# A change to a kernel

A Trainium2 kernel in Tile for eight cores. Each change is traced through the code before it is run; then its result is given, and at the end why.

## The inputs

From the reference program:

~~~python
D_MODEL = 2048
BATCH = 1
SEQ = 512
DEPTH = 1
D_MIX = D_MODEL
NSA_HEADS = 16
NSA_KV_GROUPS = 4
NSA_REP = NSA_HEADS // NSA_KV_GROUPS
HEAD_DIM = 64
NSA_WIDTH = NSA_HEADS * HEAD_DIM
GMLP_WIDTH = D_MIX - NSA_WIDTH
GMLP_GROUPS = 8
GMLP_GROUP_DIM = GMLP_WIDTH // GMLP_GROUPS
GMLP_CHUNK = 128
CMP_BLOCK = 32
CMP_STRIDE = 16
CMP_HIDDEN = 256
SEL_BLOCK = 64
SEL_TOPK = 16
WINDOW = 512
Q_BLOCK = 128
N_BRANCH = 3
Q_COLS = NSA_WIDTH
KV_COLS = NSA_KV_GROUPS * HEAD_DIM
GATE_COLS = NSA_HEADS * N_BRANCH
IN_COLS = Q_COLS + 6 * KV_COLS + GATE_COLS + 2 * GMLP_WIDTH
D_FF = 5632
CONV_WIDTH = 3
NORM_EPS = 1e-6
LN_EPS = 1e-5
NEG_BIG = -1e30
SEL_BIG = 1e9
kernel_name = "hybrid_nsa_gmlp_convffn"
_drawn_inputs = setup_float32
def setup_float32(seed: int = 0) -> dict:
    key = jax.random.key(0)
    ks = jax.random.split(key, 18)
    f32 = jnp.float32
    nrm = lambda k, shape, s: jax.random.normal(k, shape, f32) * s
    return {
        "x": nrm(ks[0], (BATCH, SEQ, D_MODEL), 1.0),
        "attn_norm_w": 1.0 + nrm(ks[1], (D_MODEL,), 0.02),
        "w_in": nrm(ks[2], (D_MODEL, IN_COLS), D_MODEL ** -0.5),
        "q_norm_w": 1.0 + nrm(ks[3], (HEAD_DIM,), 0.02),
        "k_norm_w": 1.0 + nrm(ks[4], (N_BRANCH, HEAD_DIM), 0.02),
        "cmp_pos": nrm(ks[5], (2, CMP_BLOCK, HEAD_DIM), 0.1),
        "cmp_w1": nrm(ks[6], (2, CMP_BLOCK * HEAD_DIM, CMP_HIDDEN), (CMP_BLOCK * HEAD_DIM) ** -0.5),
        "cmp_w2": nrm(ks[7], (2, CMP_HIDDEN, HEAD_DIM), CMP_HIDDEN ** -0.5),
        "gmlp_ln_w": 1.0 + nrm(ks[8], (GMLP_WIDTH,), 0.02),
        "gmlp_ln_b": nrm(ks[9], (GMLP_WIDTH,), 0.02),
        "spatial_w": nrm(ks[10], (GMLP_GROUPS, GMLP_CHUNK, GMLP_CHUNK), 0.5 * GMLP_CHUNK ** -0.5),
        "spatial_b": 1.0 + nrm(ks[11], (GMLP_GROUPS, GMLP_CHUNK), 0.1),
        "w_out": nrm(ks[12], (D_MIX, D_MODEL), D_MIX ** -0.5),
        "ffn_norm_w": 1.0 + nrm(ks[13], (D_MODEL,), 0.02),
        "w_up": nrm(ks[14], (D_MODEL, 2 * D_FF), D_MODEL ** -0.5),
        "conv_w": nrm(ks[15], (CONV_WIDTH, 2 * D_FF), CONV_WIDTH ** -0.5),
        "conv_b": nrm(ks[16], (2 * D_FF,), 0.02),
        "w_down": nrm(ks[17], (D_FF, D_MODEL), D_FF ** -0.5),
    }
def setup_float32(seed=0):
    import zlib
    import numpy as np
    out = dict(_drawn_inputs(seed))
    spreads = {}
    factors = {'attn_norm_w': 4.316,
     'q_norm_w': 8.0,
     'k_norm_w': 8.0,
     'gmlp_ln_w': 8.0,
     'gmlp_ln_b': 8.0,
     'ffn_norm_w': 4.065,
     'conv_b': 4.262}
    for name, (base, spread) in spreads.items():
        noise = np.random.default_rng([zlib.crc32(name.encode()), seed]).standard_normal(out[name].shape)
        drawn = base * np.exp(spread * noise) if base else spread * noise
        out[name] = jnp.asarray(drawn.astype(out[name].dtype))
    for name, factor in factors.items():
        out[name] = (out[name] * factor).astype(out[name].dtype)
    return out
def setup_inputs():
    return {k: jnp.asarray(v).astype(jnp.bfloat16) for k, v in setup_float32(0).items()}
~~~

## The kernel

This version passes the check below. Parts that the changes do not touch are left out, as marked.

~~~python
import numpy as np
import concourse.bass as bass
from concourse import mybir
AF = mybir.ActivationFunctionType
ALU = mybir.AluOpType
AX = mybir.AxisListType
BF = mybir.dt.bfloat16
F16 = mybir.dt.float16
F32 = mybir.dt.float32
EIGHT = ("core_a", "core_b", "hbm")
NEG = -1e30
def input_shard_spec():
    return {
        "w_out": (None, EIGHT),
        "w_down": (None, EIGHT),
        "spatial_w": (EIGHT, None, None),
        "spatial_b": (EIGHT, None),
        "gmlp_ln_w": (EIGHT,),
        "gmlp_ln_b": (EIGHT,),
        "ffn_norm_w": (EIGHT,),
    }
def _consts():
# ... lines 23 to 25 left out
    ident = np.eye(128, dtype=np.float32)
# ... lines 27 to 35 left out
    cb = np.concatenate([ident, mask_t, tri, tc_, mct], axis=1).astype(bf)
# ... lines 37 to 45 left out
    krows = np.concatenate([ks, kw, kc], axis=1).astype(np.float16)
    sl = (2.0 ** (-0.5 * np.arange(1, 17))).astype(np.float32)
    s1 = sl.astype(np.float16)
    s2 = (sl - s1.astype(np.float32)).astype(np.float16)
    qrows = np.repeat(np.stack([s1, s2], 1)[:, :, None], 512, axis=2)
    qrows = qrows.reshape(32, 512).astype(np.float16)
    par = np.stack([np.full((2, 128), v) for v in ([[0], [1]], [[1], [0]])]).astype(bf)
    return par, cb, ident.astype(np.float16), ident, krows, qrows
def kernel(tc, ins, outs):
    nc = tc.nc
    V, S, G, PE, SP = nc.vector, nc.scalar, nc.gpsimd, nc.tensor, nc.sync
# ... lines 57 to 62 left out
    ):
        def T(pool, shape, dt, name, **kw):
            return pool.tile(shape, dt, name=name, **kw)
        def PA(shape, dt=F32, tag="A"):
            ctr[0] += 1
            n = int(np.prod(shape[1:])) * (4 if dt == F32 else 2)
            tot = 512 if dt == F32 else 1024
            t = ps.tile([128, tot], dt, name=f"ps{ctr[0]}", tag=tag)
            v = t[:, : int(np.prod(shape[1:]))]
            if len(shape) == 3:
                v = v.rearrange("p (a b) -> p a b", a=shape[1])
            return v
        def W(shape, dt, name, bufs=2, pool=None):
            ctr[0] += 1
            return (pool or wk).tile(shape, dt, name=f"{name}_{ctr[0]}", tag=name, bufs=bufs)
# ... lines 78 to 80 left out
        x1g = [T(per, [128, 8, 2, 256], BF, f"x1g{h}") for h in range(2)]
# ... lines 82 to 87 left out
        kvg = [ag0f[:, h * 2048 : h * 2048 + 2048].rearrange("p (r c) -> p r c", r=8) for h in range(2)]
# ... lines 89 to 93 left out
        shared = [mix] + x1g + [lng] + ssg + [ag0t] + ag1t + [ag2t]
        wo = T(per, [128, 16, 256], BF, "wo")
        wu1 = T(per, [128, 16, 768], BF, "wu1")
        cb = T(per, [128, 1408], BF, "cb")
        id16 = T(per, [128, 128], F16, "id16")
        id32 = T(per, [128, 128], F32, "id32")
        ones32 = T(per, [128, 128], F32, "ones32")
        onesb = T(per, [128, 2], BF, "onesb")
        half_neg = T(per, [128, 8], F32, "half_neg")
        vr1 = T(per, [128, 128], BF, "vr1")
        vr2 = T(per, [128, 128], BF, "vr2")
        vc1 = T(per, [128, 64], F32, "vc1")
        vc2 = T(per, [128, 64], F32, "vc2")
        identb, mask_t = cb[:, 0:128], cb[:, 128:256]
        trim, tcm, mct = cb[:, 256:768], cb[:, 768:896], cb[:, 896:1408]
        x = ins["x"]
        win = ins["w_in"].rearrange("(k p) n -> p k n", p=128)
        pid = SP.partition_id()
        grp = pid // 2
        c_par, c_b, c_i16, c_i32, c_kr, c_qr = _consts()
        d_par = nc.inline_tensor(c_par.reshape(4, 128))
        d_b = nc.inline_tensor(c_b)
        d_i16 = nc.inline_tensor(c_i16)
        d_i32 = nc.inline_tensor(c_i32)
        d_kr = nc.inline_tensor(c_kr)
        d_qr = nc.inline_tensor(c_qr)
        par = pid % 2
        vslot = (V.partition_id() // 2) * 2
        early_cm = tc.sbuf_pool(name="early", bufs=1)
        early = early_cm.__enter__()
        wi = T(early, [128, 16, 582], BF, "wi")
        w1 = T(early, [128, 16, 256], BF, "w1")
        xT = T(early, [128, 16, 512], F16, "xT")
        wu1f = wu1[:].rearrange("p k c -> p (k c)")
        xb = [None] * 4
        def load_x(b):
            xb[b] = wu1f[:, b * 2048 : (b + 1) * 2048]
            SP.dma_start(out=xb[b], in_=x[0, b * 128 : (b + 1) * 128, :])
        S.dma_start(out=id16[:], in_=d_i16[:, :])
        S.dma_start(out=vr1[0:16, :], in_=ins["attn_norm_w"].rearrange("(r c) -> r c", c=128))
        V.memset(half_neg[:], -0.5)
        def ld(dst, src):
            SP.dma_start(out=dst, in_=src)
        def wi_load(lo, off, n):
            ld(wi[:, :, lo : lo + n], win[:, :, bass.ds(off, n)])
        QA = T(wk, [128, 2, 512], F16, "QA")
        QB = T(wk, [128, 2, 512], F16, "QB")
        KS = T(wk, [128, 512], F16, "KS")
        KW = T(wk, [128, 512], F16, "KW")
        KC = T(wk, [128, 128], F16, "KC")
        w2 = T(wk, [128, 2, 64], BF, "w2")
        spw = T(wk, [128, 128], BF, "spw")
        lnb_bc = T(wk, [128, 128], BF, "lnb_bc")
        sb_bc = T(wk, [128, 128], BF, "sb_bc")
        xs = T(per, [128, 4, 256], BF, "xs")
        for b in range(4):
            load_x(b)
        wi_load(128, grp * 64 + par * 256 + 1536, 64)
        wi_load(192, grp * 64 + par * 256 + 2048, 64)
        ld(vr1[16:32, :], ins["cmp_pos"].rearrange("i (c l) d -> (i c) (l d)", l=2)[bass.ds(par * 16, 16), :])
        for i in range(2):
            cs = slice(64 * i, 64 * i + 64)
            ld(vr1[32:33, cs], ins["q_norm_w"].rearrange("(o d) -> o d", o=1))
            ld(vr1[33:34, cs], ins["k_norm_w"][1 + i : 2 + i, :])
            ld(vr1[34:35, cs], ins["k_norm_w"][0:1, :])
        ld(vr1[35:36, :], ins["gmlp_ln_w"].rearrange("(o d) -> o d", o=1))
        ld(vr1[36:38, :], d_par[bass.ds(par * 2, 2), :])
        wi_load(0, pid * 128, 128)
        wi_load(256, pid * 6 + 2560, 6)
        wi_load(262, grp * 64 + par * 256 + 1024, 64)
        ld(w1[:], ins["cmp_w1"].rearrange("i (c p) n -> p i c n", p=128)[:, bass.ds(par, 1)])
        ld(w2[:], ins["cmp_w2"].rearrange("i (c p) n -> p i c n", p=128)[:, bass.ds(par, 1)])
        wi_load(454, pid * 128 + 3632, 128)
        ld(KS[64:128, :], d_kr[:, 0:512])
        ld(KW[0:64, :], d_kr[:, 512:1024])
        ld(KC[64:128, :], d_kr[:, 1024:1152])
        V.memset(QA[64:128], 0.0)
        V.memset(QB[0:64], 0.0)
        V.memset(KC[0:64, :], 0.0)
        for i in range(2):
            ld(QA[67:69, i], d_qr[bass.ds(pid * 4 + 2 * i, 2), :])
            ld(QB[3:5, i], d_qr[bass.ds(pid * 4 + 2 * i, 2), :])
        ld(cb[:], d_b[:, :])
        wi_load(326, pid * 128 + 2608, 128)
        V.memset(ones32[:], 1.0)
        V.memset(onesb[:], 1.0)
        ld(spw[:], ins["spatial_w"][0])
        ld(lnb_bc[:], ins["gmlp_ln_b"][:].partition_broadcast(128))
        ld(sb_bc[:], ins["spatial_b"].rearrange("o d -> (o d)").partition_broadcast(128))
        scr = T(per, [128, 64], BF, "scr")
        ntok = [0]
        last = []
        def bulk(dst, src):
            if len(last) >= 2:
                prev = last.pop(0)
                ld(scr[0:1, ntok[0] : ntok[0] + 1], prev)
                ntok[0] += 1
            ld(dst, src)
            d2 = dst[0:1]
            while len(d2.shape) > 2:
                d2 = d2[:, 0]
            last.append(d2[:, 0:1])
        ld(xs[:], x[0].rearrange("(b p) n -> p b n", p=128)[:, :, bass.ds(pid * 256, 256)])
        wor = ins["w_out"].rearrange("(k p) n -> p k n", p=128)
        for q in (2, 3, 0, 1):
            bulk(wo[:, q * 4 : q * 4 + 4], wor[:, q * 4 : q * 4 + 4])
        wup = ins["w_up"].rearrange("(k p) n -> p k n", p=128)
        def late_small():
            for w in range(4):
                src = ins["conv_w"][w] if w < 3 else ins["conv_b"]
                for half in range(2):
                    a = src[bass.ds(pid * 704 + 5632 * half, 640)].rearrange("(r c) -> r c", c=128)
                    ld(vr2[w * 11 + half * 5 : w * 11 + half * 5 + 5, :], a)
                    a = src[bass.ds(pid * 704 + 5632 * half + 640, 64)].rearrange("(o c) -> o c", o=1)
                    ld(vr2[w * 11 + 10 : w * 11 + 11, 64 * half : 64 * half + 64], a)
            ld(vr2[44:46, :], ins["ffn_norm_w"].rearrange("(r c) -> r c", c=128))
            ld(id32[:], d_i32[:, :])
        cc_cm = tc.collective(
            replica_groups=[list(range(8))], shared_outs=[t[:] for t in shared], sems=24
        )
        cc = cc_cm.__enter__()
        sem = iter(cc.sems)
        def bcast(dst, src, pat):
            s = next(sem)
            inc = cc.remote_dma_broadcast_einops(dst, src, remote_sem=s, repeat=pat)
            return lambda: cc.wait_inc(s, inc, acquire=[dst])
        def rows_to_cols(vr, vc, n):
            p_ = PA([128, 128], BF, tag="B")
            PE.transpose(p_[:, 0:n], vr[0:n, :], identb[0:n, 0:n])
            V.tensor_copy(vc[:, 0:n], p_[:, 0:n])
        def rsqrt(dst, ss, scale, eps, n, name):
            m_ = W([128, 8], F32, "rs_" + name)
            V.tensor_scalar(m_[:, 0:n], ss, scale, eps, ALU.mult, ALU.add)
            G.tensor_tensor(dst, m_[:, 0:n], half_neg[:, 0:n], ALU.pow)
        anw = T(per, [128, 16], F32, "anw")
        pan = PA([128, 16], F32, tag="B")
        PE.matmul(pan[:, 0:16], vr1[0:16, :], id16[0:16, 0:16], start=True, stop=True)
        V.tensor_copy(anw[:], pan[:, 0:16])
        def x_half(h):
            s2 = W([128, 2, 2], F32, "xss", 2)
            j1, j2 = wu1f[:, 8192:9216], wu1f[:, 9216:10240]
            for i in range(2):
                t = xb[2 * h + i]
                S.activation(j1, t[:, 0:1024], AF.Square, accum_out=s2[:, i, 0:1])
                V.tensor_tensor_reduce(
                    out=j2, in0=t[:, 1024:2048], in1=t[:, 1024:2048], op0=ALU.mult, op1=ALU.add,
                    scale=1.0, scalar=0.0, accum_out=s2[:, i, 1:2],
                )
            ss = W([128, 2], F32, "xs1", 2)
            V.tensor_tensor(ss[:], s2[:, :, 0], s2[:, :, 1], ALU.add)
            r = W([128, 2], F32, "xr", 2)
            rsqrt(r[:], ss[:], 1.0 / 2048, 1e-6, 2, "x")
            ds_ = []
            for i in range(2):
                d = W([128, 128], F16, "qkd", 4)
                V.tensor_scalar(d[:], id16[:], r[:, i : i + 1], None, ALU.mult)
                ds_.append(d)
            hs = slice(h * 256, h * 256 + 256)
            for q in range(8):
                p_ = PA([128, 2, 256], tag="AB"[q % 2])
                for j in range(2):
                    k = q * 2 + j
                    for i in range(2):
                        PE.matmul(
                            p_[:, j, i * 128 : i * 128 + 128], xb[2 * h + i][:, k * 128 : k * 128 + 128], ds_[i][:],
                            start=True, stop=True,
                        )
                if q % 2 == 0:
                    V.tensor_tensor(
                        xT[:, 2 * q : 2 * q + 2, hs], p_, anw[:, 2 * q : 2 * q + 2].unsqueeze(2).broadcast_to((128, 2, 256)), ALU.mult
                    )
                else:
                    for j in range(2):
                        S.activation(xT[:, 2 * q + j, hs], p_[:, j], AF.Copy, scale=anw[:, 2 * q + j : 2 * q + j + 1])
        CX = [T(early, [128, 512], F16, f"CX{i}") for i in range(2)]
        VT = T(wk, [128, 4, 2, 65], F16, "VT")
        V.memset(VT[:], 1.0)
        VC = T(wk, [128, 65], F16, "VC")
# ... lines 272 to 276 left out
        gat = T(wk, [128, 4, 6], F32, "gat")
        hidT = T(early, [128, 2, 128], F16, "hidT")
        V.memset(hidT[:], 0.0)
        tok2 = [T(early, [128, 320], F16, f"tok{i}") for i in range(2)]
        for i in range(2):
            V.memset(tok2[i][:, 0:64], 0.0)
        pay = T(early, [128, 4, 128], F16, "pay")
        kct = T(early, [128, 128], F16, "kct")
        V.memset(kct[:], 0.0)
        kcx = T(early, [64, 96], F16, "kcx")
        V.memset(kcx[:], 0.0)
        def proj_tok(b):
            p_ = PA([128, 262])
            for k in range(16):
                PE.matmul(p_, xT[:, k, b * 128 : b * 128 + 128], wi[:, k, 0:262], start=k == 0, stop=k == 15)
            tok = tok2[b % 2]
            sq = W([128, 256], BF, "qksq", 2, early)
            S.activation(sq[:], p_[:, 0:256], AF.Square)
            S.copy(tok[:, 64:320], p_[:, 0:256])
            S.activation(gat[:, b], p_[:, 256:262], AF.Tanh, scale=0.5)
            ss = W([128, 4], F32, "qkss")
            V.tensor_reduce(ss[:], sq[:].rearrange("p (a d) -> p a d", d=64), AX.X, ALU.add)
            r = W([128, 4], F32, "qkr")
            rsqrt(r[:], ss[:], 1.0 / 64, 1e-6, 4, "qk")
            pt = PA([128, 4, 128], tag="B")
            pk = PA([128, 2, 128], tag="B")
            d = []
            for i in range(4):
                t = W([128, 128], F16, "qkd", 4)
                V.tensor_scalar(t[:], id16[:], r[:, i : i + 1], None, ALU.mult)
                d.append(t)
            PE.matmul(pk[:, 0], tok[:, 192:320], d[2][:], start=True, stop=True)
            PE.matmul(pk[:, 1], tok[:, 192:320], d[3][:], start=True, stop=True)
            for a in range(2):
                PE.matmul(pt[:, a], tok[:, 64 + 64 * a : 192 + 64 * a], d[a][:], start=True, stop=True)
                PE.matmul(pt[:, 2 + a], tok[:, 64 * a : 128 + 64 * a], d[a][:], start=True, stop=True)
            bs = slice(b * 128, b * 128 + 128)
            kp = W([128, 128], F32, "kp", 2, early)
            for i in range(2):
                rows = slice(64 * i, 64 * i + 64)
                V.tensor_scalar(kp[rows, :], pk[rows, i], kcol[rows, 0:1], None, ALU.mult)
            V.scalar_tensor_tensor(pay[:, b], p_[:, 128:256], vc1[:, 36:37], kp[:], ALU.mult, ALU.add)
            S.activation(QA[0:64, :, bs], pt[0:64, 0:2], AF.Copy, scale=qw8_t[0:64, 0:1])
            S.activation(QB[64:128, :, bs], pt[64:128, 2:4], AF.Copy, scale=qw8_t[64:128, 0:1])
        def kv_in(h):
            hs = slice(h * 256, h * 256 + 256)
            V.tensor_copy(KS[0:64, hs], kvg[h][0:64, bass.ds(vslot, 1), :].rearrange("p o c -> p (o c)"))
            V.tensor_copy(KW[64:128, hs], kvg[h][64:128, bass.ds(vslot, 1), :].rearrange("p o c -> p (o c)"))
            V.tensor_copy(
                VT[:, 2 * h : 2 * h + 2, :, 0:64],
                kvg[h][:, bass.ds(vslot + 1, 1), :].rearrange("p o (b a d) -> p (o b) a d", b=2, a=2),
            )
        def gates():
            g = gat[:].rearrange("p b c -> p (b c)")
            V.tensor_scalar(g, g, 0.5, 0.5, ALU.mult, ALU.add)
        def proj_xc():
            p_ = PA([128, 512])
            for k in range(16):
                PE.matmul(p_, wi[:, k, 262:390], xT[:, k, :], start=k == 0, stop=k == 15)
            S.copy(CX[0][:], p_)
            p2 = PA([128, 512], tag="B")
            PE.matmul(p2, swap16[:], CX[0][:], start=True, stop=True)
            S.copy(CX[1][:], p2)
        def proj_v():
            p_ = PA([128, 4, 128])
            for b in range(4):
                for k in range(16):
                    PE.matmul(p_[:, b], xT[:, k, b * 128 : b * 128 + 128], wi[:, k, 454:582], start=k == 0, stop=k == 15)
                S.activation(vg[:, b], p_[:, b], AF.Gelu_apprx_tanh, accum_out=lns[:, b, 0:1])
                j_ = W([128, 512], BF, "sj", 1)[:, 0:128]
                V.tensor_tensor_reduce(
                    out=j_, in0=vg[:, b], in1=vg[:, b], op0=ALU.mult, op1=ALU.add, scale=1.0, scalar=0.0,
                    accum_out=lns[:, b, 1:2],
                )
        def proj_u():
            p_ = PA([128, 512])
            for k in range(16):
                PE.matmul(p_, wi[:, k, 326:454], xT[:, k, :], start=k == 0, stop=k == 15)
            S.activation(uT[:], p_, AF.Gelu_apprx_tanh)
        def compress():
# ... lines 357 to 359 left out
            for half in range(2):
                src = CX[half]
                rows = slice(64 * half, 64 * half + 64)
                ap = src[rows, :].rearrange("p (n c l) -> p n c l", c=8, l=2)
                for ch in range(2):
# ... lines 365 to 391 left out
            V.tensor_scalar(kcx[0:64, 0:32], pt[0:64, 0:32], vc1[0:64, 34:35], None, ALU.mult)
        def cc_in():
            V.tensor_copy(KC[0:64, 0:32], ccg[:, bass.ds(vslot, 1), 0:32].rearrange("p o c -> p (o c)"))
            V.tensor_copy(VC[0:32, 0:64], ccg[0:32, bass.ds(vslot + 1, 1), 32:96].rearrange("p o c -> p (o c)"))
# ... lines 396 to 400 left out
        KQ = ((KS, QA), (KW, QB))
        def att_s(h):
            for a in range(2):
                for i in range(2):
                    b = 2 * h + i
                    bs = slice(b * 128, b * 128 + 128)
                    nk = (b + 1) * 128
                    for br, (K, Q) in enumerate(KQ):
                        p_ = PA([128, 512], tag="B")
                        PE.matmul(p_[:, 0:nk], Q[:, a, bs], K[:, 0:nk], start=True, stop=True)
                        j_ = W([128, 512], BF, "sj", 1)
                        V.tensor_tensor_reduce(
                            out=j_[:, 0:nk], in0=p_[:, 0:nk], in1=trim[:, 512 - nk : 512], op0=ALU.add, op1=ALU.max,
                            scale=1.0, scalar=-3e38, accum_out=mx[h][:, a, i, br : br + 1],
                        )
        def att_sc(h):
            p_ = PA([128, 4, 32], tag="B")
            for a in range(2):
                for i in range(2):
                    b = 2 * h + i
                    bs = slice(b * 128, b * 128 + 128)
                    PE.matmul(p_[:, 2 * a + i], QA[:, a, bs], KC[:, 0:32], start=True, stop=True)
            t = W([128, 4, 32], F32, "scm", 1)
            tm = tcm[:, h * 64 : h * 64 + 64]
            for a in range(2):
                V.tensor_tensor(
                    t[:, 2 * a : 2 * a + 2].rearrange("p i n -> p (i n)"),
                    p_[:, 2 * a : 2 * a + 2].rearrange("p i n -> p (i n)"), tm, ALU.add,
                )
            V.tensor_reduce(mx[h][:, :, :, 2].rearrange("p a i -> p (a i)"), t[:], AX.X, ALU.max)
        def att_t(h):
            hs = slice(h * 256, h * 256 + 256)
            V.tensor_scalar(mt[h][:, :, :, 64:67], mx[h][:], -60000.0, -1.0, ALU.max, ALU.mult)
            V.tensor_scalar(mt[h][:, :, :, 0:3], mx[h][:], -60000.0, -1.0, ALU.max, ALU.mult)
            pm = PA([128, 4, 128], F16, tag="B")
            for a in range(2):
                for i in range(2):
                    PE.transpose(pm[:, 2 * a + i], mt[h][:, a, i], id16[:])
            V.tensor_copy(QA[64:67, :, hs], pm[64:67].rearrange("p (a i) q -> p a (i q)", a=2))
            V.tensor_copy(QB[0:3, :, hs], pm[0:3].rearrange("p (a i) q -> p a (i q)", a=2))
        PT = {}
        def att_e(h):
            blocks = (2 * h, 2 * h + 1)
            hs = slice(h * 256, h * 256 + 256)
# ... lines 445 to 501 left out
        GC = T(wk, [128, 128], F32, "GC")
# ... lines 503 to 538 left out
        x1w = [T(wk, [128, 2, 256], BF, f"x1w{h}") for h in range(2)]
        sst = [T(wk, [128, 2], F32, f"sst{h}") for h in range(2)]
        def wout(h):
            p_ = PA([128, 2, 256])
            for ct in range(2):
# ... lines 544 to 548 left out
                for R in range(8):
                    PE.matmul(p_[:, ct], wo[:, R, cs], mixA[h][:, R], start=False, stop=R == 7)
                V.tensor_scalar(x1w[h][:, ct], p_[:, ct], vc2[:, 44 + ct : 45 + ct], None, ALU.mult)
            sq = W([128, 2, 256], BF, "x1sq", 1)
            S.activation(sq[:], p_, AF.Square)
            S.copy(x1r[h][:], p_)
# ... lines 555 to 571 left out
        swap16 = T(wk, [128, 128], F16, "swap16")
        qw8_t = T(per, [128, 1], F32, "qw8")
        kcol = T(per, [128, 1], F32, "kcol")
        V.tensor_copy(swap16[:, 0:64], id16[:, 64:128])
        V.tensor_copy(swap16[:, 64:128], id16[:, 0:64])
        x_half(0)
        x_half(1)
        for half in range(2):
            for q in range(4):
                bulk(
                    wu1[:, q * 4 : q * 4 + 4, half * 384 : half * 384 + 384],
                    wup[:, q * 4 : q * 4 + 4, bass.ds(pid * 704 + 5632 * half, 384)],
                )
        late_small()
        pv = PA([128, 64], F32, tag="B")
        PE.matmul(pv[:, 0:38], vr1[0:38, :], id16[0:38, 0:38], start=True, stop=True)
        V.tensor_copy(vc1[:, 0:38], pv[:, 0:38])
        V.tensor_scalar(qw8_t[:], vc1[:, 32:33], 0.125, None, ALU.mult)
        V.tensor_tensor(kcol[:], vc1[:, 33:34], vc1[:, 37:38], ALU.mult)
        for b in range(2):
            proj_tok(b)
        w_k0 = bcast(kvg[0], pay[:, 0:2].rearrange("p b c -> p (b c)"), "R p c -> S p R c")
        w_k0()
        for b in range(2, 4):
            proj_tok(b)
        w_k1 = bcast(kvg[1], pay[:, 2:4].rearrange("p b c -> p (b c)"), "R p c -> S p R c")
        w_k1()
        gates()
        proj_xc()
# ... lines 601 to 603 left out
        proj_v()
        w_ln = bcast(lng[:], lns[:].rearrange("p b s -> p (b s)"), "R p c -> S p R c")
        w_ln()
        proj_u()
        kv_in(0)
        kv_in(1)
# ... lines 610 to 619 left out
        for half in range(2):
# ... lines 621 to 625 left out
        for half in range(2):
# ... lines 627 to 630 left out
        for half in range(2):
# ... lines 632 to 636 left out
        pv2 = PA([128, 64], F32, tag="B")
        PE.matmul(pv2[:, 0:46], vr2[0:46, :], id16[0:46, 0:46], start=True, stop=True)
        V.tensor_copy(vc2[:, 0:46], pv2[:, 0:46])
        att_s(0)
        att_s(1)
        cc_in()
        att_sc(0)
        att_t(0)
        att_sc(1)
        att_e(0)
        att_t(1)
# ... lines 648 to 650 left out
        att_e(1)
# ... lines 652 to 670 left out
        def up_cols(j):
            if j < 3:
                return [(wu1, j * 128, 128), (wu1, 384 + j * 128, 128)]
            if j < 5:
                return [(wu2, (j - 3) * 128, 128), (wu2, 256 + (j - 3) * 128, 128)]
            return [(wu2, 512, 128)]
# ... lines 677 to 703 left out
        def ffn_up(h):
            waits = []
            for j in range(6):
                up(h, j)
                if j == 2:
                    waits.append(bcast(ag0[h], actp[h][:, 0:3], "R p t c -> S p R t c"))
                if j == 4:
                    waits.append(bcast(ag1[h], actp[h][:, 3:5], "R p t c -> S p R t c"))
                if j == 5:
                    waits.append(bcast(ag2[h], actp[h][0:64, 5], "R p c -> S p R c"))
            for w in waits:
                w()
# ... lines 716 to 751 left out
~~~

## The check

Each version is built for the chip and then run in the instruction-level simulator with its race detector on. The run must end, and the outputs must be finite and agree with the reference within bounds. A version can fail by a data race, a semaphore race, a deadlock, NaN or inf, wrong values, a read of memory that it has not written, or a refusal by the build. The simulator fills memory that was never written with NaN and refuses most reads of bytes that still belong to an earlier tile. Tile gives a tile its slot at its first write; tiles of one tag take their slots in the order in which the code first writes them, while other ready work may be reordered; a deadlock over slots is found when the kernel is built.

## Change 1, to the kernel above

~~~diff
--- before.py
+++ after.py
@@ -50,7 +50,9 @@
     qrows = np.repeat(np.stack([s1, s2], 1)[:, :, None], 512, axis=2)
     qrows = qrows.reshape(32, 512).astype(np.float16)
     par = np.stack([np.full((2, 128), v) for v in ([[0], [1]], [[1], [0]])]).astype(bf)
-    return par, cb, ident.astype(np.float16), ident, krows, qrows
+    pair = (p[:, None] % 64 == p[None, :] % 64).astype(np.float32)
+    qrows = qrows.reshape(8, 2, 2, 512).transpose(0, 2, 1, 3).reshape(16, 1024)
+    return pair, par, cb, ident.astype(np.float16), ident, krows, qrows
 def kernel(tc, ins, outs):
     nc = tc.nc
     V, S, G, PE, SP = nc.vector, nc.scalar, nc.gpsimd, nc.tensor, nc.sync
@@ -65,12 +67,13 @@
             return pool.tile(shape, dt, name=name, **kw)
         def PA(shape, dt=F32, tag="A"):
             ctr[0] += 1
-            n = int(np.prod(shape[1:])) * (4 if dt == F32 else 2)
             tot = 512 if dt == F32 else 1024
             t = ps.tile([128, tot], dt, name=f"ps{ctr[0]}", tag=tag)
             v = t[:, : int(np.prod(shape[1:]))]
             if len(shape) == 3:
                 v = v.rearrange("p (a b) -> p a b", a=shape[1])
+            if len(shape) == 4:
+                v = v.rearrange("p (a b c) -> p a b c", a=shape[1], b=shape[2])
             return v
         def W(shape, dt, name, bufs=2, pool=None):
             ctr[0] += 1
@@ -110,9 +113,10 @@
         win = ins["w_in"].rearrange("(k p) n -> p k n", p=128)
         pid = SP.partition_id()
         grp = pid // 2
-        c_par, c_b, c_i16, c_i32, c_kr, c_qr = _consts()
+        c_pair, c_par, c_b, c_i16, c_i32, c_kr, c_qr = _consts()
         d_par = nc.inline_tensor(c_par.reshape(4, 128))
         d_b = nc.inline_tensor(c_b)
+        d_pair = nc.inline_tensor(c_pair)
         d_i16 = nc.inline_tensor(c_i16)
         d_i32 = nc.inline_tensor(c_i32)
         d_kr = nc.inline_tensor(c_kr)
@@ -123,19 +127,22 @@
         early = early_cm.__enter__()
         wi = T(early, [128, 16, 582], BF, "wi")
         w1 = T(early, [128, 16, 256], BF, "w1")
-        xT = T(early, [128, 16, 512], F16, "xT")
-        wu1f = wu1[:].rearrange("p k c -> p (k c)")
-        xb = [None] * 4
-        def load_x(b):
-            xb[b] = wu1f[:, b * 2048 : (b + 1) * 2048]
-            SP.dma_start(out=xb[b], in_=x[0, b * 128 : (b + 1) * 128, :])
-        S.dma_start(out=id16[:], in_=d_i16[:, :])
-        S.dma_start(out=vr1[0:16, :], in_=ins["attn_norm_w"].rearrange("(r c) -> r c", c=128))
-        V.memset(half_neg[:], -0.5)
+        xTs = [
+            x1g[i][:].rearrange("p r t c -> p (r t c)").bitcast(F16).rearrange("p (t k) -> p t k", k=8) for i in range(2)
+        ]
+        xo = T(early, [128, 1024], BF, "xo")
+        xoT = [T(early, [128, 64, 8], F16, f"xoT{i}") for i in range(2)]
+        pair = T(early, [128, 128], F32, "pair")
         def ld(dst, src):
             SP.dma_start(out=dst, in_=src)
         def wi_load(lo, off, n):
             ld(wi[:, :, lo : lo + n], win[:, :, bass.ds(off, n)])
+        for i in range(2):
+            ld(xo[64 * i : 64 * i + 64, :], x[0, bass.ds(pid * 64, 64), 1024 * i : 1024 * i + 1024])
+        S.dma_start(out=id16[:], in_=d_i16[:, :])
+        S.dma_start(out=vr1[0:16, :], in_=ins["attn_norm_w"].rearrange("(r c) -> r c", c=128))
+        S.dma_start(out=pair[:], in_=d_pair[:, :])
+        V.memset(half_neg[:], -0.5)
         QA = T(wk, [128, 2, 512], F16, "QA")
         QB = T(wk, [128, 2, 512], F16, "QB")
         KS = T(wk, [128, 512], F16, "KS")
@@ -146,40 +153,30 @@
         lnb_bc = T(wk, [128, 128], BF, "lnb_bc")
         sb_bc = T(wk, [128, 128], BF, "sb_bc")
         xs = T(per, [128, 4, 256], BF, "xs")
-        for b in range(4):
-            load_x(b)
-        wi_load(128, grp * 64 + par * 256 + 1536, 64)
-        wi_load(192, grp * 64 + par * 256 + 2048, 64)
-        ld(vr1[16:32, :], ins["cmp_pos"].rearrange("i (c l) d -> (i c) (l d)", l=2)[bass.ds(par * 16, 16), :])
+        def gld(dst, src):
+            G.dma_start(out=dst, in_=src)
+        wi_load(0, grp * 64 + par * 256 + 1536, 64)
+        wi_load(64, grp * 64 + par * 256 + 2048, 64)
+        wi_load(128, grp * 64 + par * 256 + 1024, 64)
+        gpid = G.partition_id()
+        gpar = gpid % 2
+        gld(vr1[16:32, :], ins["cmp_pos"].rearrange("i (c l) d -> (i c) (l d)", l=2)[bass.ds(gpar * 16, 16), :])
         for i in range(2):
             cs = slice(64 * i, 64 * i + 64)
-            ld(vr1[32:33, cs], ins["q_norm_w"].rearrange("(o d) -> o d", o=1))
-            ld(vr1[33:34, cs], ins["k_norm_w"][1 + i : 2 + i, :])
-            ld(vr1[34:35, cs], ins["k_norm_w"][0:1, :])
-        ld(vr1[35:36, :], ins["gmlp_ln_w"].rearrange("(o d) -> o d", o=1))
-        ld(vr1[36:38, :], d_par[bass.ds(par * 2, 2), :])
-        wi_load(0, pid * 128, 128)
-        wi_load(256, pid * 6 + 2560, 6)
-        wi_load(262, grp * 64 + par * 256 + 1024, 64)
-        ld(w1[:], ins["cmp_w1"].rearrange("i (c p) n -> p i c n", p=128)[:, bass.ds(par, 1)])
-        ld(w2[:], ins["cmp_w2"].rearrange("i (c p) n -> p i c n", p=128)[:, bass.ds(par, 1)])
-        wi_load(454, pid * 128 + 3632, 128)
-        ld(KS[64:128, :], d_kr[:, 0:512])
-        ld(KW[0:64, :], d_kr[:, 512:1024])
-        ld(KC[64:128, :], d_kr[:, 1024:1152])
-        V.memset(QA[64:128], 0.0)
-        V.memset(QB[0:64], 0.0)
-        V.memset(KC[0:64, :], 0.0)
-        for i in range(2):
-            ld(QA[67:69, i], d_qr[bass.ds(pid * 4 + 2 * i, 2), :])
-            ld(QB[3:5, i], d_qr[bass.ds(pid * 4 + 2 * i, 2), :])
-        ld(cb[:], d_b[:, :])
-        wi_load(326, pid * 128 + 2608, 128)
-        V.memset(ones32[:], 1.0)
-        V.memset(onesb[:], 1.0)
-        ld(spw[:], ins["spatial_w"][0])
-        ld(lnb_bc[:], ins["gmlp_ln_b"][:].partition_broadcast(128))
-        ld(sb_bc[:], ins["spatial_b"].rearrange("o d -> (o d)").partition_broadcast(128))
+            gld(vr1[32:33, cs], ins["q_norm_w"].rearrange("(o d) -> o d", o=1))
+            gld(vr1[33:34, cs], ins["k_norm_w"][1 + i : 2 + i, :])
+            gld(vr1[34:35, cs], ins["k_norm_w"][0:1, :])
+        gld(vr1[35:36, :], ins["gmlp_ln_w"].rearrange("(o d) -> o d", o=1))
+        gld(vr1[36:38, :], d_par[bass.ds(gpar * 2, 2), :])
+        gld(vr1[38:40, :], ins["ffn_norm_w"].rearrange("(r c) -> r c", c=128))
+        G.memset(QA[64:128], 0.0)
+        G.memset(QB[0:64], 0.0)
+        G.memset(KC[0:64, :], 0.0)
+        G.memset(ones32[:], 1.0)
+        G.memset(onesb[:], 1.0)
+        def gate(ap):
+            ld(scr[0:1, ntok[0] : ntok[0] + 1], ap if ap.dtype == BF else ap.bitcast(BF)[:, 0:1])
+            ntok[0] += 1
         scr = T(per, [128, 64], BF, "scr")
         ntok = [0]
         last = []
@@ -193,11 +190,37 @@
             while len(d2.shape) > 2:
                 d2 = d2[:, 0]
             last.append(d2[:, 0:1])
-        ld(xs[:], x[0].rearrange("(b p) n -> p b n", p=128)[:, :, bass.ds(pid * 256, 256)])
+        def loads2():
+            wi_load(192, pid * 128, 128)
+            wi_load(320, pid * 6 + 2560, 6)
+            ld(KS[64:128, :], d_kr[:, 0:512])
+            ld(KW[0:64, :], d_kr[:, 512:1024])
+            ld(w1[:], ins["cmp_w1"].rearrange("i (c p) n -> p i c n", p=128)[:, bass.ds(par, 1)])
+            ld(w2[:], ins["cmp_w2"].rearrange("i (c p) n -> p i c n", p=128)[:, bass.ds(par, 1)])
+            ld(KC[64:128, :], d_kr[:, 1024:1152])
+            ld(cb[:], d_b[:, :])
+            ld(QA[67:69], d_qr[bass.ds(pid * 2, 2), :].rearrange("s (a c) -> s a c", a=2))
+            ld(QB[3:5], d_qr[bass.ds(pid * 2, 2), :].rearrange("s (a c) -> s a c", a=2))
+            for k in range(0, 16, 8):
+                ld(wi[:, k : k + 8, 326:454], win[:, k : k + 8, bass.ds(pid * 128 + 3632, 128)])
+            ld(spw[:], ins["spatial_w"][0])
+            ld(lnb_bc[:], ins["gmlp_ln_b"][:].partition_broadcast(128))
+            ld(sb_bc[:], ins["spatial_b"].rearrange("o d -> (o d)").partition_broadcast(128))
+            for k in range(0, 16, 8):
+                ld(wi[:, k : k + 8, 454:582], win[:, k : k + 8, bass.ds(pid * 128 + 2608, 128)])
         wor = ins["w_out"].rearrange("(k p) n -> p k n", p=128)
-        for q in (2, 3, 0, 1):
-            bulk(wo[:, q * 4 : q * 4 + 4], wor[:, q * 4 : q * 4 + 4])
         wup = ins["w_up"].rearrange("(k p) n -> p k n", p=128)
+        def loads3():
+            for q in (2, 3, 0, 1):
+                bulk(wo[:, q * 4 : q * 4 + 4], wor[:, q * 4 : q * 4 + 4])
+            ld(xs[:], x[0].rearrange("(b p) n -> p b n", p=128)[:, :, bass.ds(pid * 256, 256)])
+            for q in range(4):
+                for half in range(2):
+                    bulk(
+                        wu1[:, q * 4 : q * 4 + 4, half * 384 : half * 384 + 384],
+                        wup[:, q * 4 : q * 4 + 4, bass.ds(pid * 704 + 5632 * half, 384)],
+                    )
+            late_small()
         def late_small():
             for w in range(4):
                 src = ins["conv_w"][w] if w < 3 else ins["conv_b"]
@@ -206,7 +229,6 @@
                     ld(vr2[w * 11 + half * 5 : w * 11 + half * 5 + 5, :], a)
                     a = src[bass.ds(pid * 704 + 5632 * half + 640, 64)].rearrange("(o c) -> o c", o=1)
                     ld(vr2[w * 11 + 10 : w * 11 + 11, 64 * half : 64 * half + 64], a)
-            ld(vr2[44:46, :], ins["ffn_norm_w"].rearrange("(r c) -> r c", c=128))
             ld(id32[:], d_i32[:, :])
         cc_cm = tc.collective(
             replica_groups=[list(range(8))], shared_outs=[t[:] for t in shared], sems=24
@@ -217,10 +239,6 @@
             s = next(sem)
             inc = cc.remote_dma_broadcast_einops(dst, src, remote_sem=s, repeat=pat)
             return lambda: cc.wait_inc(s, inc, acquire=[dst])
-        def rows_to_cols(vr, vc, n):
-            p_ = PA([128, 128], BF, tag="B")
-            PE.transpose(p_[:, 0:n], vr[0:n, :], identb[0:n, 0:n])
-            V.tensor_copy(vc[:, 0:n], p_[:, 0:n])
         def rsqrt(dst, ss, scale, eps, n, name):
             m_ = W([128, 8], F32, "rs_" + name)
             V.tensor_scalar(m_[:, 0:n], ss, scale, eps, ALU.mult, ALU.add)
@@ -229,43 +247,49 @@
         pan = PA([128, 16], F32, tag="B")
         PE.matmul(pan[:, 0:16], vr1[0:16, :], id16[0:16, 0:16], start=True, stop=True)
         V.tensor_copy(anw[:], pan[:, 0:16])
-        def x_half(h):
-            s2 = W([128, 2, 2], F32, "xss", 2)
-            j1, j2 = wu1f[:, 8192:9216], wu1f[:, 9216:10240]
-            for i in range(2):
-                t = xb[2 * h + i]
-                S.activation(j1, t[:, 0:1024], AF.Square, accum_out=s2[:, i, 0:1])
-                V.tensor_tensor_reduce(
-                    out=j2, in0=t[:, 1024:2048], in1=t[:, 1024:2048], op0=ALU.mult, op1=ALU.add,
-                    scale=1.0, scalar=0.0, accum_out=s2[:, i, 1:2],
+        ss2 = T(early, [128, 2], F32, "ss2")
+        xj = T(early, [128, 1024], BF, "xj")
+        S.activation(xj[:, 0:512], xo[:, 0:512], AF.Square, accum_out=ss2[:, 0:1])
+        V.tensor_tensor_reduce(
+            out=xj[:, 512:1024], in0=xo[:, 512:1024], in1=xo[:, 512:1024], op0=ALU.mult, op1=ALU.add,
+            scale=1.0, scalar=0.0, accum_out=ss2[:, 1:2],
+        )
+        ss = T(early, [128, 1], F32, "ss1")
+        V.tensor_tensor(ss[:], ss2[:, 0:1], ss2[:, 1:2], ALU.add)
+        psx = PA([128, 2], tag="B")
+        PE.matmul(psx[:, 0:1], pair[:], ss[:], start=True, stop=True)
+        xr = T(early, [128, 1], F32, "xr")
+        rsqrt(xr[:], psx[:, 0:1], 1.0 / 2048, 1e-6, 1, "x")
+        xd = T(early, [128, 128], F16, "xd")
+        V.tensor_scalar(xd[:], id16[:], xr[:, 0:1], None, ALU.mult)
+        w_x = []
+        for q in range(2):
+            p_ = PA([128, 4, 2, 64], tag="A")
+            for j in range(4):
+                k = 4 * q + j
+                PE.matmul(
+                    p_.rearrange("p k i t -> p k (i t)")[:, j], xo[:, k * 128 : k * 128 + 128], xd[:], start=True, stop=True
                 )
-            ss = W([128, 2], F32, "xs1", 2)
-            V.tensor_tensor(ss[:], s2[:, :, 0], s2[:, :, 1], ALU.add)
-            r = W([128, 2], F32, "xr", 2)
-            rsqrt(r[:], ss[:], 1.0 / 2048, 1e-6, 2, "x")
-            ds_ = []
-            for i in range(2):
-                d = W([128, 128], F16, "qkd", 4)
-                V.tensor_scalar(d[:], id16[:], r[:, i : i + 1], None, ALU.mult)
-                ds_.append(d)
-            hs = slice(h * 256, h * 256 + 256)
-            for q in range(8):
-                p_ = PA([128, 2, 256], tag="AB"[q % 2])
-                for j in range(2):
-                    k = q * 2 + j
-                    for i in range(2):
-                        PE.matmul(
-                            p_[:, j, i * 128 : i * 128 + 128], xb[2 * h + i][:, k * 128 : k * 128 + 128], ds_[i][:],
-                            start=True, stop=True,
-                        )
-                if q % 2 == 0:
-                    V.tensor_tensor(
-                        xT[:, 2 * q : 2 * q + 2, hs], p_, anw[:, 2 * q : 2 * q + 2].unsqueeze(2).broadcast_to((128, 2, 256)), ALU.mult
-                    )
-                else:
-                    for j in range(2):
-                        S.activation(xT[:, 2 * q + j, hs], p_[:, j], AF.Copy, scale=anw[:, 2 * q + j : 2 * q + j + 1])
-        CX = [T(early, [128, 512], F16, f"CX{i}") for i in range(2)]
+            for i in range(2):
+                ks_ = slice(8 * i + 4 * q, 8 * i + 4 * q + 4)
+                V.tensor_tensor(
+                    xoT[i][:, :, 4 * q : 4 * q + 4], p_[:, :, i].rearrange("p k t -> p t k"),
+                    anw[:, ks_].unsqueeze(1).broadcast_to((128, 64, 4)), ALU.mult,
+                )
+        for i in range(2):
+            w_x.append(
+                bcast(
+                    xTs[i].rearrange("p (r t) k -> p r (t k)", r=8), xoT[i][:].rearrange("p t k -> p (t k)"),
+                    "R p c -> S p R c",
+                )
+            )
+        for w in w_x:
+            w()
+        gate(xoT[0][0:1, 0, 7:8])
+        gate(xoT[1][0:1, 0, 7:8])
+        loads2()
+        loads3()
+        CX = T(early, [128, 512], F16, "CX")
         VT = T(wk, [128, 4, 2, 65], F16, "VT")
         V.memset(VT[:], 1.0)
         VC = T(wk, [128, 65], F16, "VC")
@@ -277,47 +301,85 @@
         gat = T(wk, [128, 4, 6], F32, "gat")
         hidT = T(early, [128, 2, 128], F16, "hidT")
         V.memset(hidT[:], 0.0)
-        tok2 = [T(early, [128, 320], F16, f"tok{i}") for i in range(2)]
+        tokq = [T(early, [128, 2, 256], F16, f"tokq{i}") for i in range(2)]
         for i in range(2):
-            V.memset(tok2[i][:, 0:64], 0.0)
+            G.memset(tokq[i][:], 0.0)
+        pxs, pqs = {}, {}
         pay = T(early, [128, 4, 128], F16, "pay")
         kct = T(early, [128, 128], F16, "kct")
         V.memset(kct[:], 0.0)
         kcx = T(early, [64, 96], F16, "kcx")
         V.memset(kcx[:], 0.0)
-        def proj_tok(b):
-            p_ = PA([128, 262])
-            for k in range(16):
-                PE.matmul(p_, xT[:, k, b * 128 : b * 128 + 128], wi[:, k, 0:262], start=k == 0, stop=k == 15)
-            tok = tok2[b % 2]
-            sq = W([128, 256], BF, "qksq", 2, early)
-            S.activation(sq[:], p_[:, 0:256], AF.Square)
-            S.copy(tok[:, 64:320], p_[:, 0:256])
-            S.activation(gat[:, b], p_[:, 256:262], AF.Tanh, scale=0.5)
-            ss = W([128, 4], F32, "qkss")
-            V.tensor_reduce(ss[:], sq[:].rearrange("p (a d) -> p a d", d=64), AX.X, ALU.add)
-            r = W([128, 4], F32, "qkr")
-            rsqrt(r[:], ss[:], 1.0 / 64, 1e-6, 4, "qk")
-            pt = PA([128, 4, 128], tag="B")
-            pk = PA([128, 2, 128], tag="B")
-            d = []
+        def blk_x(b, k):
+            return xTs[k // 8][:, b * 128 : b * 128 + 128, k % 8]
+        def proj_x(h):
+            p_ = PA([128, 2, 192])
+            pxs[h] = p_
+            for i in range(2):
+                for k in range(16):
+                    PE.matmul(p_[:, i], blk_x(2 * h + i, k), wi[:, k, 0:192], start=k == 0, stop=k == 15)
+        def proj_q(h):
+            p_ = PA([128, 2, 134])
+            pqs[h] = p_
+            for i in range(2):
+                for k in range(16):
+                    PE.matmul(p_[:, i], blk_x(2 * h + i, k), wi[:, k, 192:326], start=k == 0, stop=k == 15)
+        def diags(r):
+            out_ = []
             for i in range(4):
                 t = W([128, 128], F16, "qkd", 4)
                 V.tensor_scalar(t[:], id16[:], r[:, i : i + 1], None, ALU.mult)
-                d.append(t)
-            PE.matmul(pk[:, 0], tok[:, 192:320], d[2][:], start=True, stop=True)
-            PE.matmul(pk[:, 1], tok[:, 192:320], d[3][:], start=True, stop=True)
+                out_.append(t)
+            return out_
+        def stats(src):
+            sq = W([128, 2, 128], BF, "qksq", 2, early)
+            S.activation(sq[:], src, AF.Square)
+            ss_ = W([128, 4], F32, "qkss")
+            V.tensor_reduce(ss_[:], sq[:].rearrange("p b (a d) -> p (b a) d", d=64), AX.X, ALU.add)
+            r = W([128, 4], F32, "qkr")
+            rsqrt(r[:], ss_[:], 1.0 / 64, 1e-6, 4, "qk")
+            return r
+        def chain_x(h):
+            hs = slice(h * 256, h * 256 + 256)
+            p_ = pxs[h]
+            r = stats(p_[:, :, 0:128])
+            tx = W([128, 2, 128], F16, "tokx", 2, early)
+            S.copy(tx[:], p_[:, :, 0:128])
+            tcx = W([128, 2, 128], F16, "tokc", 2, early)
+            for i in range(2):
+                V.tensor_copy(tcx[:, :, 64 * i : 64 * i + 64], p_[:, :, 128:192])
+            d = diags(r)
+            pk = PA([128, 4, 128], tag="B")
+            for x_ in range(2):
+                for i in range(2):
+                    PE.matmul(pk[:, 2 * x_ + i], tx[:, i], d[2 * i + x_][:], start=True, stop=True)
+            kp = W([128, 2, 128], F32, "kp", 2, early)
+            for x_ in range(2):
+                rows = slice(64 * x_, 64 * x_ + 64)
+                V.tensor_scalar(kp[rows], pk[rows, 2 * x_ : 2 * x_ + 2], kcol[rows, 0:1], None, ALU.mult)
+            V.scalar_tensor_tensor(pay[:, 2 * h : 2 * h + 2], p_[:, :, 0:128], vc1[:, 36:37], kp[:], ALU.mult, ALU.add)
+            pc = PA([128, 2, 128], tag="B")
+            for i in range(2):
+                PE.matmul(pc[:, i], tcx[:, i], id16[:], start=True, stop=True)
+            S.copy(CX[:, hs], pc.rearrange("p b t -> p (b t)"))
+        def chain_q(h):
+            hs = slice(h * 256, h * 256 + 256)
+            p_ = pqs[h]
+            r = stats(p_[:, :, 0:128])
+            tq = tokq[h]
+            S.copy(tq[:, :, 64:192], p_[:, :, 0:128])
+            S.activation(gat[:, 2 * h : 2 * h + 2], p_[:, :, 128:134], AF.Tanh, scale=0.5)
+            d = diags(r)
+            pa = PA([128, 2, 2, 128], tag="B")
+            pb = PA([128, 2, 2, 128], tag="B")
             for a in range(2):
-                PE.matmul(pt[:, a], tok[:, 64 + 64 * a : 192 + 64 * a], d[a][:], start=True, stop=True)
-                PE.matmul(pt[:, 2 + a], tok[:, 64 * a : 128 + 64 * a], d[a][:], start=True, stop=True)
-            bs = slice(b * 128, b * 128 + 128)
-            kp = W([128, 128], F32, "kp", 2, early)
-            for i in range(2):
-                rows = slice(64 * i, 64 * i + 64)
-                V.tensor_scalar(kp[rows, :], pk[rows, i], kcol[rows, 0:1], None, ALU.mult)
-            V.scalar_tensor_tensor(pay[:, b], p_[:, 128:256], vc1[:, 36:37], kp[:], ALU.mult, ALU.add)
-            S.activation(QA[0:64, :, bs], pt[0:64, 0:2], AF.Copy, scale=qw8_t[0:64, 0:1])
-            S.activation(QB[64:128, :, bs], pt[64:128, 2:4], AF.Copy, scale=qw8_t[64:128, 0:1])
+                for i in range(2):
+                    PE.matmul(pa[:, a, i], tq[:, i, 64 + 64 * a : 192 + 64 * a], d[2 * i + a][:], start=True, stop=True)
+                    PE.matmul(pb[:, a, i], tq[:, i, 64 * a : 128 + 64 * a], d[2 * i + a][:], start=True, stop=True)
+            S.activation(QA[0:64, :, hs], pa[0:64].rearrange("p a i t -> p a (i t)"), AF.Copy, scale=qw8_t[0:64, 0:1])
+            V.tensor_scalar(
+                QB[64:128, :, hs], pb[64:128].rearrange("p a i t -> p a (i t)"), qw8_t[64:128, 0:1], None, ALU.mult
+            )
         def kv_in(h):
             hs = slice(h * 256, h * 256 + 256)
             V.tensor_copy(KS[0:64, hs], kvg[h][0:64, bass.ds(vslot, 1), :].rearrange("p o c -> p (o c)"))
@@ -329,19 +391,11 @@
         def gates():
             g = gat[:].rearrange("p b c -> p (b c)")
             V.tensor_scalar(g, g, 0.5, 0.5, ALU.mult, ALU.add)
-        def proj_xc():
-            p_ = PA([128, 512])
-            for k in range(16):
-                PE.matmul(p_, wi[:, k, 262:390], xT[:, k, :], start=k == 0, stop=k == 15)
-            S.copy(CX[0][:], p_)
-            p2 = PA([128, 512], tag="B")
-            PE.matmul(p2, swap16[:], CX[0][:], start=True, stop=True)
-            S.copy(CX[1][:], p2)
         def proj_v():
             p_ = PA([128, 4, 128])
             for b in range(4):
                 for k in range(16):
-                    PE.matmul(p_[:, b], xT[:, k, b * 128 : b * 128 + 128], wi[:, k, 454:582], start=k == 0, stop=k == 15)
+                    PE.matmul(p_[:, b], blk_x(b, k), wi[:, k, 326:454], start=k == 0, stop=k == 15)
                 S.activation(vg[:, b], p_[:, b], AF.Gelu_apprx_tanh, accum_out=lns[:, b, 0:1])
                 j_ = W([128, 512], BF, "sj", 1)[:, 0:128]
                 V.tensor_tensor_reduce(
@@ -351,16 +405,15 @@
         def proj_u():
             p_ = PA([128, 512])
             for k in range(16):
-                PE.matmul(p_, wi[:, k, 326:454], xT[:, k, :], start=k == 0, stop=k == 15)
+                PE.matmul(p_, wi[:, k, 454:582], xTs[k // 8][:, :, k % 8], start=k == 0, stop=k == 15)
             S.activation(uT[:], p_, AF.Gelu_apprx_tanh)
         def compress():
             nn = 31
             ph = PA([128, 2, 32], tag="B")
             blk = W([128, 16, 32], F16, "blk", 1, early)
             for half in range(2):
-                src = CX[half]
                 rows = slice(64 * half, 64 * half + 64)
-                ap = src[rows, :].rearrange("p (n c l) -> p n c l", c=8, l=2)
+                ap = CX[rows, :].rearrange("p (n c l) -> p n c l", c=8, l=2)
                 for ch in range(2):
                     V.tensor_tensor(
                         blk[rows, ch * 8 : ch * 8 + 8, 0:nn],
@@ -548,7 +601,7 @@
                     PE.matmul(p_[:, ct, i * 128 : i * 128 + 128], xs[:, 2 * h + i, cs], identb, start=False, stop=False)
                 for R in range(8):
                     PE.matmul(p_[:, ct], wo[:, R, cs], mixA[h][:, R], start=False, stop=R == 7)
-                V.tensor_scalar(x1w[h][:, ct], p_[:, ct], vc2[:, 44 + ct : 45 + ct], None, ALU.mult)
+                V.tensor_scalar(x1w[h][:, ct], p_[:, ct], vc1[:, 38 + ct : 39 + ct], None, ALU.mult)
             sq = W([128, 2, 256], BF, "x1sq", 1)
             S.activation(sq[:], p_, AF.Square)
             S.copy(x1r[h][:], p_)
@@ -569,44 +622,41 @@
                 V.tensor_scalar(d[:], id32[:], r[:, i : i + 1], None, ALU.mult)
                 PE.matmul(p_[:, i * 128 : i * 128 + 128], ones32[:], d[:], start=True, stop=True)
             V.tensor_copy(R2[h][:], p_)
-        swap16 = T(wk, [128, 128], F16, "swap16")
         qw8_t = T(per, [128, 1], F32, "qw8")
         kcol = T(per, [128, 1], F32, "kcol")
-        V.tensor_copy(swap16[:, 0:64], id16[:, 64:128])
-        V.tensor_copy(swap16[:, 64:128], id16[:, 0:64])
-        x_half(0)
-        x_half(1)
-        for half in range(2):
-            for q in range(4):
-                bulk(
-                    wu1[:, q * 4 : q * 4 + 4, half * 384 : half * 384 + 384],
-                    wup[:, q * 4 : q * 4 + 4, bass.ds(pid * 704 + 5632 * half, 384)],
-                )
-        late_small()
         pv = PA([128, 64], F32, tag="B")
-        PE.matmul(pv[:, 0:38], vr1[0:38, :], id16[0:38, 0:38], start=True, stop=True)
-        V.tensor_copy(vc1[:, 0:38], pv[:, 0:38])
+        PE.matmul(pv[:, 0:40], vr1[0:40, :], id16[0:40, 0:40], start=True, stop=True)
+        V.tensor_copy(vc1[:, 0:40], pv[:, 0:40])
         V.tensor_scalar(qw8_t[:], vc1[:, 32:33], 0.125, None, ALU.mult)
         V.tensor_tensor(kcol[:], vc1[:, 33:34], vc1[:, 37:38], ALU.mult)
-        for b in range(2):
-            proj_tok(b)
+        proj_x(0)
+        proj_x(1)
+        chain_x(0)
         w_k0 = bcast(kvg[0], pay[:, 0:2].rearrange("p b c -> p (b c)"), "R p c -> S p R c")
+        proj_q(0)
+        chain_x(1)
+        w_k1 = bcast(kvg[1], pay[:, 2:4].rearrange("p b c -> p (b c)"), "R p c -> S p R c")
         w_k0()
-        for b in range(2, 4):
-            proj_tok(b)
-        w_k1 = bcast(kvg[1], pay[:, 2:4].rearrange("p b c -> p (b c)"), "R p c -> S p R c")
         w_k1()
-        gates()
-        proj_xc()
+        chain_q(0)
         compress()
         w_cc = bcast(ccg, kcx[:], "R p c -> S p R c")
         w_cc()
+        proj_q(1)
+        chain_q(1)
+        kv_in(0)
+        att_s(0)
         proj_v()
         w_ln = bcast(lng[:], lns[:].rearrange("p b s -> p (b s)"), "R p c -> S p R c")
         w_ln()
+        kv_in(1)
+        att_s(1)
+        gates()
+        cc_in()
+        att_sc(0)
+        att_t(0)
+        att_e(0)
         proj_u()
-        kv_in(0)
-        kv_in(1)
         gmlp_setup()
         early_cm.__exit__(None, None, None)
         late_cm = tc.sbuf_pool(name="late", bufs=1)
@@ -634,20 +684,11 @@
                 in_=wdr.rearrange("(m t) x n -> t x m n", t=2)[half, 640:704],
             )
         V.memset(tail[:], 0.0)
-        pv2 = PA([128, 64], F32, tag="B")
-        PE.matmul(pv2[:, 0:46], vr2[0:46, :], id16[0:46, 0:46], start=True, stop=True)
-        V.tensor_copy(vc2[:, 0:46], pv2[:, 0:46])
-        att_s(0)
-        att_s(1)
-        cc_in()
-        att_sc(0)
-        att_t(0)
         att_sc(1)
-        att_e(0)
-        att_t(1)
         att_o(0)
         w_a0 = bcast(mixA[0], oT[0][:], "R p c -> S p R c")
         w_a0()
+        att_t(1)
         att_e(1)
         gmlp()
         w_b0 = bcast(mixB[0], bT[0][:], "R p c -> S p R c")
@@ -668,6 +709,9 @@
         w_x1()
         w_s1()
         r2(0)
+        pv2 = PA([128, 64], F32, tag="B")
+        PE.matmul(pv2[:, 0:44], vr2[0:44, :], id16[0:44, 0:44], start=True, stop=True)
+        V.tensor_copy(vc2[:, 0:44], pv2[:, 0:44])
         def up_cols(j):
             if j < 3:
                 return [(wu1, j * 128, 128), (wu1, 384 + j * 128, 128)]
~~~

### Trace

1. Hunks in order.
- `_consts`: adds `pair`, re-lays `qrows` as 16x1024.
- `PA`: accepts 4-D shapes.
- Setup: `xT` goes; `xTs` are F16 views of the shared `x1g`; `xo`, `xoT`, `pair` are new in `early`.
- Loads: the small ones move to `gld`, memsets to `G`; `wi` columns are permuted; `loads2`, `loads3`, `gate` are added.
- `vr1` gains rows 38:40, `vr2` loses 44:46; `rows_to_cols` and `swap16` go.
- `x_half` becomes a 64-token norm per core plus two broadcasts (two more `sems`).
- `proj_tok` splits into `proj_x`, `proj_q`, `chain_x`, `chain_q`; `CX` becomes one tile.
- The driver is reordered: attention of half 0 up to `att_e(0)` moves before `proj_u`, `pv2` after `r2(0)`.

2. Omitted code: `_consts`, `att_e`, `att_o`, `compress`, `down`, `gmlp`, `gmlp_setup` and `wout` are partly left out. The binding of `p` in `_consts` and any other user of `swap16` are not printed, so nothing is concluded about them.

3. `qrows`. Old row index is head*2+s, and core pid owns heads 2pid and 2pid+1. `reshape(8, 2, 2, 512)` is (pid, a, s, c); after the transpose, row pid*2+s holds (a, c). `ld(QA[67:69], ...)` moves s to partitions as [2, 2, 512], matching `QA[67:69]`. Values agree with the old per-`i` loads.

4. Norm. `xo[64*i+t]` holds token pid*64+t, columns 1024i onward. `ss` is [128,1]; the matmul with `pair` adds partitions p and p±64, so both halves get the full 2048 sum, scaled by 1/2048. Only column 0 of `psx` is written and only it is read. `rsqrt` reads PSUM on Vector into SBUF `m_`, then the GpSimd power sees SBUF only. The Trainium skill's PSUM page forbids GpSimd a PSUM operand, and none is given.

5. Transposed blocks. For q=0, j=0: `xo[:, 0:128]` against `xd` gives column 64i+t = x[t, 1024i+c]*r. For q=1, j=3 the chunk is k=7. `p_` is 4*2*64 = 512 fp32, exactly one bank. The evacuation takes `p_[:, :, i]` as (t, k), times `anw[:, 8i+4q : 8i+4q+4]`: global chunk 8i+k, correct. The four pieces fill all 64x8 entries of each `xoT[i]`.

6. Broadcast shape. `x1g[i]` has 8*2*256 = 4096 two-byte elements; the view is 512 tokens by 8. The destination is [128, 8, 512] and the source [128, 512], the same pattern form as `kvg`. Slot r holds tokens 64r to 64r+63, so `blk_x(b, k)` reads `xTs[k // 8][:, b*128 : b*128+128, k % 8]`: b=0,k=0 is chunk 0 and b=3,k=15 is chunk 7 of `xTs[1]`. Operand dim 0 remains the partition; later steps stay within the row. Semaphores: twelve broadcasts before the FFN in the visible flow or its paired waits, six in `ffn_up`, plus two gives 20 of 24, not counting any in `down`.

7. Does `x1g` still get read as `xTs` when a peer sends its later x1 data? A peer's `wout(0)` consumes `mixA[0]` and the gated branch from every core. This core's `bT` needs `uT` and `vg`, hence the matmuls of `proj_u` and `proj_v`. `proj_q(1)` stands earlier in tag A, before `proj_v`; the skill's TensorE page says matmuls start and complete in program order. All reads of both views thus precede this core's branch payload, and the peer cannot send x1 before receiving it. The initial broadcast meets no earlier access of `x1g`.

8. Accumulation in shared banks. `proj_x` opens group i=1 with `start` in the bank of i=0, which clears that bank's bits. In loop order i=0 has finished k=15 by then, and the same tile's TensorE instructions keep queue order. `proj_q` at 2*134 and `proj_x` at 2*192 fp32 fit in 2 KiB.

9. `wi` map. 0:128 is the slc/win pair, 128:192 comp, 192:320 q, 320:326 gate, 326:454 offset 3632 (v), 454:582 offset 2608 (u). `proj_x` reads 0:192, `proj_q` 192:326, `proj_v` 326:454, `proj_u` 454:582. Every range is written before its first reader, by direct loads or `loads2()`.

10. `chain_x`. `stats` indexes r by 2b+a; `pk[2x+i]` uses `d[2 * i + x_]`, correct for block i, half x. `kp[rows]` is [64,2,128] from `pk[rows, 2x:2x+2]`. `kcol` and `vc1[:, 36:37]` are computed by `pv` earlier in the code. `tcx` duplicates the 64 comp columns, so `CX` rows 0:64 and 64:128 both hold comp: what `CX[0]` low and swapped `CX[1]` high held.

11. `chain_q`. q sits at 64:192 of a 256-wide zeroed row. a=1: `pa` takes 128:256, rows 0:64 are head 1, the rest zero; `pb` takes 64:192, rows 64:128 are head 1. a=0 likewise gives head 0. Scalars and operands start at partition 64 where the output does. `tokq` is fully written by the GpSimd memset.

12. Slots. Could tag A or B cycle? `proj_x(1)` may wait for `pxs[0]`, freed by `chain_x(0)`, which needs only B tiles and earlier data. `proj_q(0)` precedes `chain_x(1)`, but `pxs[1]` is already written, and `proj_q(0)` waits at most for `chain_x(0)` or `chain_x(1)`. With one A slot `proj_q(0)` would need `chain_x(1)`, which itself needs nothing from `proj_q(0)`. No cycle. `diags` takes four `qkd` tiles, matching bufs 4.

13. Cross-core waits: both x sends precede both waits, and each k send precedes its wait. `gate` reads the local `xoT` only, so SP waits for nothing remote there; its F16 element is bitcast to BF to match `scr`. `scr`, `late_small` and `ntok` exist before the calls.

14. Attention order. `att_s(0)` follows `chain_q(0)` and `kv_in(0)` and needs only keys 0:256. `att_s(1)` follows `chain_q(1)` and `kv_in(1)`. `att_t(0)` writes max rows in the first half only, so `att_sc(1)` still sees zeros in its half until `att_t(1)`. `cc_in` precedes `att_sc(0)`. `trim` comes from `cb`, loaded in `loads2`.

15. `vc1`/`vc2`. `vr1[38:40]` holds ffn_norm; `pv` covers 0:40, and `wout` reads `vc1[:, 38+ct]`. `vr2` rows 0:43 are all written by `late_small`; `pv2` sits before `up`. `early` loses `xT` (16 KiB) and gains less.

16. Forecast: no fault was found. The riskiest new access is `x1g` doing double duty across cores; the `uT`/`vg` dependency of `bT`, with in-order TensorE completion, closes it. Residual doubt lies in unprinted users of removed names. The change should pass.

Verdict before the run: it passes the check (chance of passing: 77 in 100).

### Result

The version passed the check.

## Why change 1 passed

A near version was refused by the build:

~~~text
AssertionError: matmul: the stationary operand (lhsT) lowers to [[8192, 128], [1024, 2], [1, 64]], which must be a [K, M] pattern with exactly one free dimension (got 3 dims including the partition dim); slice or rearrange lhsT so its free dims merge (the compiler back end: "RHS AP can only have one free dimension")
~~~

From that version to this one (the hunks that bear on the fault; 4 others are left out):

~~~diff
--- before.py
+++ after.py
@@ -128,8 +128,9 @@
         wi = T(early, [128, 16, 582], BF, "wi")
         w1 = T(early, [128, 16, 256], BF, "w1")
-        xT = T(early, [128, 8, 16, 64], F16, "xT")
-        shared.append(xT)
+        xTs = [
+            x1g[i][:].rearrange("p r t c -> p (r t c)").bitcast(F16).rearrange("p (t k) -> p t k", k=8) for i in range(2)
+        ]
         xo = T(early, [128, 1024], BF, "xo")
-        xoT = T(early, [128, 16, 64], F16, "xoT")
+        xoT = [T(early, [128, 64, 8], F16, f"xoT{i}") for i in range(2)]
         pair = T(early, [128, 128], F32, "pair")
         def ld(dst, src):
@@ -273,11 +274,11 @@
                 ks_ = slice(8 * i + 4 * q, 8 * i + 4 * q + 4)
                 V.tensor_tensor(
-                    xoT[:, ks_], p_[:, :, i], anw[:, ks_].unsqueeze(2).broadcast_to((128, 4, 64)), ALU.mult
+                    xoT[i][:, :, 4 * q : 4 * q + 4], p_[:, :, i].rearrange("p k t -> p t k"),
+                    anw[:, ks_].unsqueeze(1).broadcast_to((128, 64, 4)), ALU.mult,
                 )
-        for q in range(2):
-            ks_ = slice(8 * q, 8 * q + 8)
+        for i in range(2):
             w_x.append(
                 bcast(
-                    xT[:, :, ks_].rearrange("p r k t -> p r (k t)"), xoT[:, ks_].rearrange("p k t -> p (k t)"),
+                    xTs[i].rearrange("p (r t) k -> p r (t k)", r=8), xoT[i][:].rearrange("p t k -> p (t k)"),
                     "R p c -> S p R c",
                 )
@@ -311,5 +312,5 @@
         V.memset(kcx[:], 0.0)
         def blk_x(b, k):
-            return xT[:, 2 * b : 2 * b + 2, k, :]
+            return xTs[k // 8][:, b * 128 : b * 128 + 128, k % 8]
         def proj_x(h):
             p_ = PA([128, 2, 192])
~~~

The easiest place to break was the layout of the gathered x, because `blk_x` hands it straight to `PE.matmul` as the stationary operand in `proj_x`, `proj_q` and `proj_v`. The deciding rule comes from the message: lhsT must be [K, M] with exactly one free dimension.

The near version had `xT` as [128, 8, 16, 64], and `blk_x` returned `xT[:, 2 * b : 2 * b + 2, k, :]`. Its 128 tokens are two slots 1024 elements apart (16 × 64), each 64 long. The two free dims cannot merge, giving exactly the refused [[8192, 128], [1024, 2], [1, 64]].

The passing version puts the chunk innermost. `xoT[i]` is [128, 64, 8], and the evacuation writes it through `rearrange("p k t -> p t k")`. One sender's slot is 64 × 8 = 512 contiguous elements. Slot r+1 therefore continues slot r in the same token step of 8, and `xTs[k // 8][:, b * 128 : b * 128 + 128, k % 8]` is one free dim: 128 elements, step 8. Values stay right because `ks_` = 8i+4q onward pairs each chunk with its own `anw` columns, and `k // 8`, `k % 8` invert that.

The views share `x1g`, whose later x1 broadcast must follow these reads. The detector reported nothing there in the simulated run. No chip run is given.

The trace in hindsight. The forecast was right. Step 6 came nearest: it derived the layout and `blk_x` correctly, but closed on "later steps stay within the row" and never tested the stationary operand for a single free dimension, the real risk. Step 7 is not proved: "stands earlier in tag A" fixes only the first write of each tile, so it does not by itself put all 32 matmuls of `proj_q(1)` before those of `proj_v`. "the peer cannot send x1 before receiving it" rests on `gmlp`, of which no line is printed, and on `wout`, which is only partly printed. Step 2 is loose in the same way: it calls `att_o`, `down`, `gmlp` and `gmlp_setup` partly left out, but their bodies are not printed at all. Step 15's "rows 0:43" should be 0:44, the 44 rows that `late_small` writes and `pv2` reads. Step 6's total of 20 semaphores agrees with the printed calls but assumes the unprinted sends are symmetric, and it leaves out the four broadcasts of `down`, which make it 24 of 24. The pass settles the build doubts about `p` and `swap16`, and shows no reported race on `x1g`.

To carry over. When a gathered tensor is re-laid so that a slice of it becomes a matmul's stationary operand, work out the slice's steps and counts and check that its free dims merge into one across the senders' slots.
